# A change to a kernel

A Trainium2 kernel in raw Bass. Each change is traced through the code before it is run; then its result is given, and at the end why.

## The inputs

From the reference program:

~~~python
D_MODEL = 2048
BATCH = 1
SEQ = 512
DEPTH = 1
DEC_BATCH = 8
DEC_SEQ = 1
PAST_LEN = 4096
PAGE_SIZE = 128
MIX_WIDTH = D_MODEL
POOL_WIDTH = D_MODEL // 4
POOL_WINDOWS = (2, 4, 8, 16)
POOL_GROUPS = len(POOL_WINDOWS)
POOL_GROUP_DIM = POOL_WIDTH // POOL_GROUPS
POOL_STATE = max(POOL_WINDOWS) - 1
CONV_WIDTH = D_MODEL // 4
CONV_K = 3
ATT_WIDTH = MIX_WIDTH - POOL_WIDTH - CONV_WIDTH
HEAD_DIM = 128
N_HEADS = ATT_WIDTH // HEAD_DIM
D_FF = ((8 * D_MODEL // 3 + 255) // 256) * 256
FFN_K = 3
QBLOCK = 128
EPS = 1e-6
D_IN = POOL_WIDTH + 3 * CONV_WIDTH + 3 * ATT_WIDTH + N_HEADS
kernel_name = "hybrid_pool_conv_fox_step"
_drawn_inputs = setup_inputs
def setup_inputs(seed: int = 0) -> dict:
    key = jax.random.key(seed)
    ks = jax.random.split(key, 32)
    f32 = jnp.float32
    n_pages = PAST_LEN // PAGE_SIZE
    n_used = DEC_BATCH * n_pages
    n_pool = n_used + max(1, n_used // 4)
    nrm = lambda k, shape: jax.random.normal(k, shape, f32)
    perm = jax.random.permutation(ks[0], n_pool)[:n_used]
    page_table = perm.reshape(DEC_BATCH, n_pages).astype(jnp.int32)
    return {
        "x_prompt": nrm(ks[1], (BATCH, SEQ, D_MODEL)),
        "x_sample": nrm(ks[2], (DEC_BATCH, DEC_SEQ, D_MODEL)),
        "cache_k": nrm(ks[3], (DEPTH, n_pool, PAGE_SIZE, N_HEADS, HEAD_DIM)),
        "cache_v": nrm(ks[4], (DEPTH, n_pool, PAGE_SIZE, N_HEADS, HEAD_DIM)),
        "cache_logf": jax.nn.log_sigmoid(2.5 + nrm(ks[5], (DEPTH, n_pool, PAGE_SIZE, N_HEADS))),
        "state_pool": nrm(ks[6], (DEPTH, DEC_BATCH, POOL_STATE, POOL_WIDTH)),
        "state_conv": nrm(ks[7], (DEPTH, DEC_BATCH, CONV_K - 1, CONV_WIDTH)),
        "state_ffn": nrm(ks[8], (DEPTH, DEC_BATCH, FFN_K - 1, D_FF)),
        "page_table": page_table,
        "norm1_g": 1.0 + 0.05 * nrm(ks[9], (DEPTH, D_MODEL)),
        "w_in": nrm(ks[10], (DEPTH, D_MODEL, D_IN)) * D_MODEL ** -0.5,
        "b_f": jax.random.uniform(ks[11], (DEPTH, N_HEADS), f32, 1.0, 4.0),
        "pool_w": nrm(ks[12], (DEPTH, POOL_GROUPS, POOL_GROUP_DIM, POOL_GROUP_DIM)) * POOL_GROUP_DIM ** -0.5,
        "pool_scale": 1.0 + 0.05 * nrm(ks[13], (DEPTH, POOL_WIDTH)),
        "conv_w": nrm(ks[14], (DEPTH, CONV_K, CONV_WIDTH)) * CONV_K ** -0.5,
        "q_norm_g": 1.0 + 0.05 * nrm(ks[15], (DEPTH, HEAD_DIM)),
        "k_norm_g": 1.0 + 0.05 * nrm(ks[16], (DEPTH, HEAD_DIM)),
        "out_norm_g": 1.0 + 0.05 * nrm(ks[17], (DEPTH, MIX_WIDTH)),
        "w_o": nrm(ks[18], (DEPTH, MIX_WIDTH, D_MODEL)) * MIX_WIDTH ** -0.5,
        "norm2_g": 1.0 + 0.05 * nrm(ks[19], (DEPTH, D_MODEL)),
        "w_up": nrm(ks[20], (DEPTH, D_MODEL, 2 * D_FF)) * D_MODEL ** -0.5,
        "ffn_conv_w": nrm(ks[21], (DEPTH, FFN_K, D_FF)) * FFN_K ** -0.5,
        "ffn_conv_b": 0.02 * nrm(ks[22], (DEPTH, D_FF)),
        "w_down": nrm(ks[23], (DEPTH, D_FF, D_MODEL)) * D_FF ** -0.5,
    }
def setup_inputs(seed=0):
    import zlib
    import numpy as np
    out = dict(_drawn_inputs(seed))
    spreads = {}
    factors = {'pool_scale': 2.98, 'ffn_conv_b': 7.335}
    for name, (base, spread) in spreads.items():
        noise = np.random.default_rng([zlib.crc32(name.encode()), seed]).standard_normal(out[name].shape)
        drawn = base * np.exp(spread * noise) if base else spread * noise
        out[name] = __import__('jax').numpy.asarray(drawn.astype(out[name].dtype))
    for name, factor in factors.items():
        out[name] = (out[name] * factor).astype(out[name].dtype)
    return out
~~~

## The kernel

This version passes the check below. Parts that the changes do not touch are left out, as marked.

~~~python
import concourse.bass as bass
import numpy as np
from concourse import mybir
from contextlib import ExitStack
F32 = mybir.dt.float32
F32R = mybir.dt.float32r
I32 = mybir.dt.int32
ALU = mybir.AluOpType
ACT = mybir.ActivationFunctionType
AX = mybir.AxisListType
P = 128
D_MODEL = 2048
SEQ = 512
DEC = 8
T = SEQ + DEC
HALF = T // 2
HEADS = 8
HD = 128
PAST = 4096
PAGES = PAST // P
# ... lines 21 to 23 left out
D_FF = 5632
KT = D_MODEL // P
FT = D_FF // P
FG = 4
GROUPS = FT // FG
EPS = 1e-6
SCALE = HD ** -0.5
MASKED = -1e30
T_U, T_B, T_C, T_X, T_Q, T_K, T_V, T_F = 0, 4, 8, 12, 16, 24, 32, 40
G1, G2, GO, PS, CW, QG, KG, FW, FB = 0, 16, 32, 48, 52, 64, 65, 66, 198
PARAM_ROWS = 66
RAW = 4096
CHUNK = 1024
RING = 4
# ... lines 38 to 60 stand in the diff
            done += take
            at += 1
# ... lines 63 to 69 stand in the diff
LAST = V_END[-1]
assert LAST + 4 < SLOTS
def value_places():
    slot_of = {n: s for s, pages in VALUES.items() for n in pages}
    places, held, loads = [], {}, [0] * RING + [DEC * PAGES // RING] * RING
    for n in range(DEC * PAGES):
        b = n % (2 * RING if K_END[-1] < slot_of[n] < TAIL else RING)
        loads[b] += 1
        places.append((b, loads[b], held.get(b, -1)))
        held[b] = n
    return places, max(held.get(b, -1) for b in range(RING, 2 * RING)), loads
# ... lines 81 to 87 stand in the diff
class Count:
    def __init__(self, sem):
        self.sem, self.base, self.n = sem, 0, 0
    def inc(self, ins):
        ins.then_inc(self.sem, 1)
        self.n += 1
        return ins
    def value(self):
        return self.base + self.n
    def loop(self, i, start, per):
        self.base, self.n = i * per + start, 0
    def after(self, value):
        self.base, self.n = value, 0
def hybrid_layer_kernel(nc, a, o):
    ctx = ExitStack()
    with ctx:
# ... lines 104 to 115 left out
        kring = r1[:, 0:RING * 1024].rearrange("p (s n) -> p s n", s=RING)
        vring = r1[:, KT * T - RING * 1024:KT * T].rearrange("p (s n) -> p s n", s=RING)
        with nc.sbuf_tensor("t_auxW", [P, 2 * RAW], F32) as auxW:
            pass
        wraw = sb("wraw", [P, 2, RAW])
# ... lines 121 to 135 left out
        ptr = sb("ptr", [1, DEC * PAGES], I32)
        pti = sb("pti", [P, 2], I32)
        fraw = sb("fraw", [P, KT, HEADS])
        S = sb("S", [P, PAGES, HEADS])
        pr = sb("pr", [P, PAGES, HEADS])
# ... lines 141 to 147 left out
        maxall = sb("maxall", [P, DEC, HEADS])
# ... lines 149 to 181 left out
        rsx, rsq = maxall[:, 0, :], denall[0:DEC, 0, :]
# ... lines 183 to 186 left out
        ps = ctx.enter_context(nc.psum_tensor("ps", [P, 8, 512], F32))
# ... lines 188 to 203 left out
        w_loaded = [sem(f"weights_loaded{j}") for j in range(2)]
# ... lines 205 to 214 left out
        k_loaded = [sem(f"k_page_loaded{j}") for j in range(RING)]
        v_loaded = [sem(f"v_page_loaded{j}") for j in range(RING)]
# ... lines 217 to 220 left out
        c_se, c_mx, c_dg, c_sub, c_p, c_ps = sems(
# ... lines 222 to 232 left out
        h_stored = [[sem(f"head_{n}_stored{j}") for j in range(2)] for n in ("values", "keys")]
# ... lines 234 to 242 left out
        y_norm = sem("sample_norm_step")
        res_loaded, x2_ready, x2_moved = sems("residual_loaded x2_ready x2_moved")
        ws_full, ws_kept, ws_tr = sems("sample_out_full sample_out_kept sample_out_transposed")
# ... lines 246 to 261 left out
        R_Q, R_IN, R_O, R_F = 0, 4, 20, 28
# ... lines 263 to 266 left out
        PRIME = RING
        (Y_SQ, Y_TOT, Y_RED, Y_LOG, Y_RS, Y_N, YA_SQ, YA_TOT, YA_RED, YA_LOG, YA_RS, YA_N, Y_O1, Y_O2, Y_O3, Y_OUT,
# ... lines 269 to 291 left out
        cz = auxL[:, 3328:3842]
        krs = auxL[0:DEC, 0:1024]
        vrs = auxL[0:DEC, 1024:2048]
        ymix = aux1[:, :].rearrange("p (k t) -> p k t", k=KT)
        sets = [aux0[:, 3584 * b:3584 * (b + 1)] for b in range(2)]
        qkv = [x[:, 0:1536].rearrange("p (c t) -> p c t", c=3) for x in sets]
        sqs = [x[:, 1536:2560].rearrange("p (c t) -> p c t", c=2) for x in sets]
        krow = [x[:, 2560:3072] for x in sets]
        vrow = [x[:, 3072:3584] for x in sets]
        crow = aux0[0:HEADS, 7168:7680]
        cmh = aux0[0:HEADS, 7680:8192]
        at = [0, P, 3 * P, 6 * P, 10 * P]
        probs2 = [auxL[:, at[i]:at[i + 1]] for i in range(4)]
# ... lines 305 to 312 stand in the diff
        def conv_slot(s):
            g, j = divmod(s - MIX0 - 1, 3)
            return g if j == 0 and 0 <= g < CONV_T else None
        def x2(t):
            if t < 8:
                return xT[:, t, 0:SEQ]
            at = 4096 + (t - 8) * SEQ if t < 14 else (t - 14) * SEQ
            return work[:, at:at + SEQ]
        abuf = work[:, 4160:5204].rearrange("p (s t) -> p s t", s=2)
        cv = work[:, 5204:6244].rearrange("p (s t) -> p s t", s=2)
        fcur = work[:, 6244:6260].rearrange("p (j i) -> p j i", j=4)
        stfT = work[:, 6260:6964].rearrange("p (s f) -> p s f", s=2 * DEC)
        ast = work[:, 6964:7404].rearrange("p (s f) -> p s f", s=DEC + 2)
# ... lines 326 to 342 left out
        def _(pool):
# ... lines 344 to 359 left out
            tv = tri.rearrange("p (a c) -> p a c", c=PAGES)
            cst.inc(pool.affine_select(out=tv, in_=tv, compare_op=ALU.is_ge, fill=0.0, base=PAGES - 1,
                                       pattern=[[PAGES, P // PAGES], [0, PAGES]], channel_multiplier=-1))
# ... lines 363 to 371 left out
            sv = sel.rearrange("p (a c) -> p a c", c=PAGES)
            cst.inc(pool.affine_select(out=sv, in_=sv, compare_op=ALU.is_equal, fill=0.0, base=0,
                                       pattern=[[-1, DEC], [0, PAGES]], channel_multiplier=1))
# ... lines 375 to 396 left out
            def value_loads(pages):
                pages = [n for n in pages if V_PLACES[n][0] < RING]
                numbers = [pool.value_load(ptr[0:1, n:n + 1], min_val=0, max_val=N_POOL - 1) for n in pages]
                for n, g in zip(pages, numbers):
                    b, _, held = V_PLACES[n]
                    pool.wait_ge(v_used, held + 1 + PRIME)
                    pool.dma_start(vring[:, b, :],
                                   v_pages[bass.ds(g, 1), :, :].rearrange("a p n -> (a p) n")).then_inc(v_loaded[b], 16)
            for s in range(SLOTS):
                value_loads(VALUES.get(s, []))
                if s == MIX0 + 12:
                    sample_stores()
            for i in range(RING):
                pool.wait_ge(v_used, DEC * PAGES + i + 1)
                pool.dma_start(vring[:, i, :], w_o_v[:, 10 + i // 2, 1024 * (i % 2):1024 * (i % 2 + 1)])\
                    .then_inc(v_loaded[i], 16)
# ... lines 413 to 423 left out
        def _(sp):
# ... lines 425 to 429 left out
            def rows(lo, n, ap):
                at, row = (0, lo) if lo < P else (lo // P, lo % P)
                sp.dma_start(pv[row:row + n, at * P:(at + 1) * P], ap).then_inc(prow_loaded, 16)
# ... lines 433 to 453 left out
            def load_raw(n, slot, source, col, k=KT, width=2 * P):
                if n >= 2:
                    sp.wait_ge(w_lo, n * 4 - 4)
                if R_O + 2 <= n <= R_F + 1:
                    sp.wait_ge(ws_full, n - R_O - 1)
                sp.dma_start(wraw[:, slot, :].rearrange("p (k n) -> p k n", k=k),
                             source[:, :, bass.ds(col, width)]).then_inc(w_loaded[slot], 16)
# ... lines 461 to 467 left out
            def page(ring, pages, loads, used, g, r, p):
                sp.wait_ge(used, r * PAGES + (p + 1))
                sp.dma_start(ring[:, p % RING, :],
                             pages[bass.ds(g, 1), :, :].rearrange("a p n -> (a p) n")).then_inc(loads[p % RING], 16)
# ... lines 472 to 477 left out
            def load_q(r):
                if r >= 2:
                    sp.wait_ge(k_used, (r - 1) * PAGES + PRIME)
                sp.dma_start(qcur[r % 2], scrq[r:r + 1, :].broadcast_to([P, HEADS * HD])).then_inc(q_loaded[r % 2], 16)
            def weights(s):
                n, late = divmod(s + 7, 4)
                if late == 0 and 3 <= n < R_O:
# ... lines 485 to 489 left out
            for s in range(KEY0, SLOTS):
                weights(s)
                for r in range(2, DEC):
                    if s == K_END[r - 1] - 4:
                        load_q(r)
                if s in (HEAD0 + 14, HEAD0 + 18):
                    m = (s - HEAD0 - 14) // 4
# ... lines 497 to 500 left out
                    load_raw(R_O + m, m, w_o_v, 2 * m * P)
                if s == TAIL:
                    sp.wait_ge(k_used, DEC * PAGES + PRIME)
# ... lines 504 to 515 left out
                for n, g in zip(kp, kg):
                    page(kring, k_pages, k_loaded, k_used, g, *divmod(n, PAGES))
                vp = [n for n in VALUES.get(s, []) if V_PLACES[n][0] >= RING]
                vg = [number(n) for n in vp]
                for n, g in zip(vp, vg):
                    b, _, held = V_PLACES[n]
                    if held < 0:
                        sp.wait_ge(k_used, DEC * PAGES + PRIME)
                    else:
                        sp.wait_ge(v_used, held + 1 + PRIME)
                    sp.dma_start(kring[:, b - RING, :],
                                 v_pages[bass.ds(g, 1), :, :].rearrange("a p n -> (a p) n")).then_inc(k_loaded[b - RING], 16)
                n, late = divmod(s - OUT0 + 6, 4)
                if late == 0 and 2 <= n < 8:
                    load_raw(R_O + n, n % 2, w_o_v, 2 * n * P)
# ... lines 531 to 536 left out
            sp.dma_start(wraw[:, 1, :].rearrange("p (k n) -> p k n", k=2), out_rows(8)).then_inc(w_loaded[1], 16)
            sp.wait_ge(v_used, DEC * PAGES + PRIME)
            sp.dma_start(strows, a["state_ffn"].rearrange("l b j (t n) -> t (l b j) n", n=P)).then_inc(g_states, 16)
            sp.wait_ge(w_lo, 4 * R_F + 4)
            sp.dma_start(wraw[:, 0, :].rearrange("p (k n) -> p k n", k=2), out_rows(12)).then_inc(w_loaded[0], 16)
            sp.wait_ge(y_norm, Y_O1)
            sp.dma_start(wraw[:, 1, :].rearrange("p (k n) -> p k n", k=2), out_rows(14)).then_inc(w_loaded[1], 16)
# ... lines 544 to 548 left out
            def down(i, n, slot, m):
                sp.wait_ge(w_lo, n * 4 - 4)
                rows_ = w_down_v[:, bass.ds(i * FG, FG), 1024 * m:1024 * (m + 1)]
                sp.dma_start(wraw[:, slot, :].rearrange("p (k n) -> p k n", k=FG), rows_).then_inc(w_loaded[slot], 16)
# ... lines 553 to 580 left out
        def _(pe):
# ... lines 582 to 594 left out
            for i in range(16):
                j, g = divmod(i, 4)
# ... lines 597 to 615 left out
            def sample_q(n):
                pe.wait_ge(w_loaded[n % 2], 16 * (n // 2 + 1))
                if n == 0:
                    pe.wait_ge(q_step, Q_X)
                for k in range(KT):
                    lane = 32 * (k % 4)
                    last = mm(ps[lane:lane + DEC, 7 - n // 2, 256 * (n % 2):256 * (n % 2 + 1)], xsn[:, k, :],
                              wraw[:, n % 2, 256 * k:256 * (k + 1)], k < 4, k >= KT - 4)
# ... lines 624 to 642 left out
            def products(s, u, kt):
                k = kt % 8
                block_h = wh[:, s, k * P:(k + 1) * P]
                block_l = wl[:, s, k * P:(k + 1) * P]
                for w, x in ((block_h, xh), (block_h, xl), (block_l, xh)):
                    for b in range(2):
                        last = mm(ps[:, 2 * u + b, 0:HALF], w, x[:, kt, b * HALF:(b + 1) * HALF],
                                  kt == 0 and w is block_h and x is xh, kt == KT - 1 and w is block_l)
                return last
            def first_tiles(g, t, normed, us, before=None):
                for u in us:
                    pe.wait_ge(acc_free[u], t)
                for kt in range(KT):
                    half = kt // 8
                    if before is not None:
                        before(kt)
                    pe.wait_ge(n_lo, normed + kt + 1)
                    if kt % 8 == 0:
                        pe.wait_ge(w_lo, g + 2 * us[-1] + half + 1)
                    for u in us:
                        last = products(2 * u + half, u, kt)
                        if u == 0 and kt == 7:
# ... lines 665 to 676 left out
            def biases_full(ns):
                pe.wait_ge(e_bias, 1)
                for i in ns:
                    if i >= 2:
                        pe.wait_ge(e_kept, i - 1)
                    for n in range(4):
                        c, h = divmod(4 * i + n, HEADS)
# ... lines 684 to 699 left out
            def value_page(r, p):
                b, load, _ = V_PLACES[r * PAGES + p]
                pe.wait_ge((v_loaded + k_loaded)[b], 16 * load)
                buf = vring[:, b, :] if b < RING else kring[:, b - RING, :]
                for c in range(2):
                    lane = 32 * (2 * (p % 2) + c)
                    last = mm(ps[lane:lane + HEADS, 4, :], Eb[:, r * PAGES + p, :], buf[:, c * 512:(c + 1) * 512],
                              p < 2, p >= PAGES - 2)
                last.then_inc(v_used, 1)
            def value_pages(pages):
                for n in pages:
                    r, p = divmod(n, PAGES)
                    if p == 0:
                        pe.wait_ge(c_p, r + 1)
                        if r:
                            pe.wait_ge(o_rows, r)
                        else:
                            pe.wait_ge(o_zero, 1)
                    value_page(r, p)
            def misc(s):
                if s not in MISC_N:
# ... lines 721 to 734 stand in the diff
                    for h in range(HEADS):
                        last = mm(ps[:, 7, 144 + h:145 + h], osb[:, (h % 4) * P:(h % 4 + 1) * P], quad[:, h:h + 1])
                last.then_inc(m_written, 1)
            def states():
                for b in range(2):
                    pe.wait_ge(acc_free[b], CHUNKS // 4 + 1)
                pe.wait_ge(p_states, 48)
                for g in range(POOL_G):
                    tr(ps[:, 0, g * 120:(g + 1) * 120], strow[:, g * P:(g + 1) * P], 120)
                    last = tr(ps[:, 1, g * 16:(g + 1) * 16], cstrow[:, g * P:(g + 1) * P], 16)
                last.then_inc(p_tr, 1)
                pe.wait_ge(s_sq, 1)
                mm(ps[:, 6, 0:64], ones[:, :], sm[:, :, :].rearrange("p h b -> p (h b)")).then_inc(s_sum, 1)
# ... lines 748 to 792 left out
            def head(h, stage):
                b = h % 2
                if stage == 0:
                    rows_of(h, 0)
                if stage == 1:
                    pe.wait_ge(h_sq, h + 1)
                    if h:
                        pe.wait_ge(h_done, h)
                        pe.wait_ge(h_pC, 4 * h)
                    else:
                        pe.wait_ge(s_pd, 2)
                    mm(ps[:, 6, :], ones[:, :], sqs[b][:, 0, :])
                    mm(ps[:, 2, :], ones[:, :], sqs[b][:, 1, :]).then_inc(h_sum, 1)
                if stage == 2:
                    pe.wait_ge(h_cm, h + 1)
                    pe.wait_ge(h_ln, h + 1)
                    for i in range(4):
                        s = scores_ps(i)
                        mm(s, ones[0:HEADS, :], cmh[:, 0:(i + 1) * P], True, False)
                        last = mm(s[:, i * P:(i + 1) * P], ident[:, :], cmask[:, :], False, False)
                    last.then_inc(h_bias, 1)
                if stage == 3:
                    pe.wait_ge(h_qk, h + 1)
                    for i in range(4):
                        last = mm(scores_ps(i), qkv[b][:, 0, i * P:(i + 1) * P], qkv[b][:, 1, 0:(i + 1) * P], False, True)
                    last.then_inc(h_S, 1)
                    rows_of(h, 1)
                if stage == 5:
                    pe.wait_ge(h_pn, h + 1)
                    pe.wait_ge(h_e, h + 1)
                    for i in range(4):
                        for k in range(i + 1):
                            last = tr(scores_ps(i)[:, k * P:(k + 1) * P], probs2[i][:, k * P:(k + 1) * P], P)
                        last.then_inc(h_pT, 1)
                if stage == 6:
                    pe.wait_ge(h_pC, 4 * h + 4)
                    pe.wait_ge(h_rowsC, 2 * h + 2)
                    for k in range(4):
                        last = mm(ps[:, 6, k * P:SEQ], vrow[b][:, k * P:(k + 1) * P], pT[:, k, k * P:SEQ], k == 0, k == 3)
                    last.then_inc(h_O, 1)
            def out_chunk(c, at, pages):
                t, half = divmod(c, 2)
                u = t % 2
                if half == 0:
                    pe.wait_ge(acc_free[u], CHUNKS // 4 + 1 + t // 2)
                if c == 2:
                    pe.wait_ge(x_rb, 3)
                pe.wait_ge(w_lo, CHUNKS + c + 1)
                for k in range(8):
                    kt = 8 * half + k
                    if c < 2:
                        pe.wait_ge(x_lo, kt + 1)
                    block_h = wh[:, c % 4, k * P:(k + 1) * P]
                    block_l = wl[:, c % 4, k * P:(k + 1) * P]
                    for w, x in ((block_h, xh), (block_h, xl), (block_l, xh)):
                        last = mm(ps[:, 2 * u, :], w, x[:, kt, 0:SEQ], kt == 0 and w is block_h and x is xh,
                                  kt == KT - 1 and w is block_l)
                    if k == 7:
                        last.then_inc(w_used, 1)
                    if k == at:
                        value_pages(pages)
            def sample_out(n):
                pe.wait_ge(w_loaded[n % 2], 16 * ((R_O + n) // 2 + 2))
                if n:
                    pe.wait_ge(ws_kept, n)
                else:
                    pe.wait_ge(y_norm, Y_N)
                for k in range(8):
                    lane = 32 * (k % 4)
                    last = mm(ps[lane:lane + DEC, 5, 0:256], gS[:, k * DEC:(k + 1) * DEC],
                              wraw[:, n % 2, 256 * k:256 * (k + 1)], k < 4, k >= 4)
                last.then_inc(ws_full, 1)
            def sample_out_columns(n):
                pe.wait_ge(ws_kept, n + 1)
                for j in range(2):
                    at = (2 * n + j) * DEC
                    last = mm(ps[:, 6, at:at + DEC], wtmp[:, j * P:(j + 1) * P], lane8[:, :])
                last.then_inc(ws_tr, 1)
            def sample_out_attention(k0, rows):
                for k in (k0, k0 + 1):
                    for c in range(4):
                        last = mm(ps[32 * c:32 * c + DEC, 5, :], gS[:, k * DEC:(k + 1) * DEC], rows(k - k0, c),
                                  k == 8, k == KT - 1)
                return last
# ... lines 877 to 886 left out
            for s in range(2, SLOTS):
                late = VALUES.get(s, [])
                if s < CHUNKS:
# ... lines 890 to 902 left out
                    tails()
                if s == 9:
                    biases_full((0, 1))
                if s == 10:
                    biases_full((2, 3))
                if s == 16:
                    pe.wait_ge(q_step, QO_SQ)
                    mm(ps[:, 6, 0:64], ones[:, :], sm[:, :, :].rearrange("p h b -> p (h b)")).then_inc(q_step, 1)
                if s == CHUNKS:
                    states()
                if s in (CHUNKS + 2, CHUNKS + 3):
                    sample_rows(s - CHUNKS - 2)
                if s in (MIX0 + 5, MIX0 + 11):
# ... lines 916 to 927 stand in the diff
                    pe.wait_ge(x_log, 2)
                    pe.wait_ge(y_norm, Y_SQ)
                    mm(ps[:, 5, 0:64], ones[:, :], sqS[:, 0:64]).then_inc(y_norm, 1)
                if s == TAIL:
                    pe.wait_ge(h_rowsC, 2 * HEADS)
                    mix_totals((2,))
                if s == LAST + 2:
# ... lines 935 to 955 stand in the diff
                            .then_inc(y_norm, 1)
                    if (u, kt) == (0, 10):
                        pe.wait_ge(w_loaded[1], 16 * (R_O // 2 + 7))
                        sample_out_attention(14, lambda k, c: wraw[:, 1, 2048 * k + 512 * c:2048 * k + 512 * (c + 1)])\
                            .then_inc(y_norm, 1)
                    if (u, kt) == (0, 13):
                        pe.wait_ge(y_norm, Y_OUT)
                        for t in range(KT):
                            last = mm(ps[:, 7, 256 + t * DEC:256 + (t + 1) * DEC], osb[:, (t % 4) * P:(t % 4 + 1) * P],
                                      ident[:, 32 * (t // 4):32 * (t // 4) + DEC])
                        last.then_inc(y_norm, 1)
                    if (u, kt) == (1, 0):
                        pe.wait_ge(y_norm, Y2_SQ)
# ... lines 969 to 973 left out
                for b in range(2):
                    if b:
                        pe.wait_ge(y_norm, Y2_LO)
                    for u in range(2):
# ... lines 978 to 980 left out
                        for kt in range(KT):
                            if b == 0:
                                between(u, kt)
                                if u == 0:
                                    pe.wait_ge(n_lo, KT + kt + 1)
                            c, k = divmod(kt, 8)
                            block_h = wh[:, 2 * u + c, k * P:(k + 1) * P]
                            block_l = wl[:, 2 * u + c, k * P:(k + 1) * P]
                            for w, x in ((block_h, xh), (block_h, xl), (block_l, xh)):
                                last = mm(ps[:, 2 * u + b, 0:HALF], w, x[:, kt, b * HALF:(b + 1) * HALF],
                                          kt == 0 and w is block_h and x is xh, kt == KT - 1 and w is block_l)
# ... lines 992 to 997 left out
            def down(i, c0, t0, after=None):
                g = i * 24 + 4 * R_F
                for c in range(8):
# ... lines 1001 to 1003 left out
                    for m in range(2):
                        pe.wait_ge(acc_free[m], i * 12 + (t0 + c + 1))
                        for k in range(FG):
                            at = k * 256 + m * P
                            block_h = wh[:, c % 4, at:at + P]
                            block_l = wl[:, c % 4, at:at + P]
# ... lines 1010 to 1041 left out
        def _(act):
# ... lines 1043 to 1050 left out
            for i in range(0, 16, 2):
                j, g = divmod(i, 4)
# ... lines 1053 to 1076 left out
            def heads(group):
                lo, hi, _, _ = norm_groups[group]
                for t in range(lo, hi):
# ... lines 1080 to 1086 left out
                    if group == 0 and t in (3, 6):
                        head(0, 2 + t // 6)
# ... lines 1089 to 1096 left out
            def raw_chunk(c, down):
                raw, q = wraw[:, (c // 4) % 2, :], c % 4
                if down:
                    return raw.rearrange("p (k n) -> p k n", k=FG)[:, :, q * 256:(q + 1) * 256]
                m, half = divmod(q, 2)
# ... lines 1102 to 1104 left out
            def head(g, c, down=False):
                if c % 4 == 0:
                    n = g // 4 + c // 4
                    late = 0 if n <= R_F else (n % 2) + 1
                    act.wait_ge(w_loaded[n % 2], 16 * (n // 2 + 2 + late))
                act.wait_ge(w_used, g + (c + 1))
                copy(blocks(wh, c, down), raw_chunk(c, down)).then_inc(w_hi, 1)
# ... lines 1112 to 1121 left out
            head(0, 0)
            head(0, 1)
# ... lines 1124 to 1151 left out
            def load_pools():
                act.wait_ge(w_lo, CHUNKS)
# ... lines 1154 to 1159 left out
            def load_mixers():
                act.wait_ge(w_used, 4 + CHUNKS)
# ... lines 1162 to 1197 left out
            def prompt_head(h, stage):
                b = h % 2
                if stage == 0:
                    act.wait_ge(h_loaded[b], 16 * (h // 2 + 1))
                    act.activation(sqs[b], qkv[b][:, 0:2, :], ACT.Square).then_inc(h_sq, 1)
                    head_rows(h, 0)
                if stage == 1:
                    act.wait_ge(h_sum, h + 1)
                    act.activation(sqs[b][:, 0, :], ps[:, 6, :], ACT.Ln, bias=epsc[:, :], scale=1.0 / HD)
                    act.activation(sqs[b][:, 1, :], ps[:, 2, :], ACT.Ln, bias=epsc[:, :], scale=1.0 / HD)\
                       .then_inc(h_ln, 1)
                    act.wait_ge(h_ln, h + 1)
                    act.activation(sqs[b], sqs[b], ACT.Exp, scale=-0.5).then_inc(h_rs, 1)
                    if h:
                        act.wait_ge(h_done, h)
                        mix_square(7 + h, 7 + h)
                if stage == 3:
                    head_rows(h, 1)
                if stage == 4:
                    act.wait_ge(h_mx, h + 1)
                    if h == 0:
                        act.wait_ge(r_stored, 96)
                        act.wait_ge(v_done, CONV_T)
                    for i in range(4):
                        last = act.activation(probs2[i], scores_ps(i), ACT.Exp, bias=nmax[:, i:i + 1],
                                              accum_out=rsum[:, i:i + 1])
                    last.then_inc(h_e, 1)
                    if h + 2 < HEADS:
                        act.wait_ge(h_rowsF, 2 * h + 2)
                        load_head(h + 2)
                if stage == 5:
                    for i in range(4):
                        act.wait_ge(h_pT, 4 * h + i + 1)
                        copy(pT[:, 0:i + 1, i * P:(i + 1) * P],
                             scores_ps(i).rearrange("p (k t) -> p k t", t=P)).then_inc(h_pC, 1)
                if stage == 6:
                    act.wait_ge(h_O, h + 1)
                    copy(ymix[:, 8 + h, 0:SEQ], ps[:, 6, :]).then_inc(h_done, 1)
# ... lines 1236 to 1250 left out
            for s in range(SLOTS):
                if s + 4 < CHUNKS:
                    head(0, s + 4)
                if s == CHUNKS - 4:
                    load_pools()
                if s == CHUNKS:
                    load_mixers()
                if s % 2 and s < CHUNKS:
# ... lines 1259 to 1263 left out
                for n in {9: (0, 1), 10: (2, 3)}.get(s, ()):
                    act.wait_ge(e_full, n + 1)
                    c, h = divmod(4 * n, HEADS)
# ... lines 1267 to 1270 left out
                if s == CHUNKS:
# ... lines 1272 to 1275 left out
                if s in (CHUNKS + 2, CHUNKS + 3):
                    rows_out(s - CHUNKS - 2)
                if s in (MIX0 + 5, MIX0 + 11):
                    rows_out((s - MIX0 - 5) // 3 + 2)
                    rows_out((s - MIX0 - 5) // 3 + 3)
                g = pool_slot(s - 1)
                if g is not None:
                    pool_out(g)
                g = conv_slot(s - 1)
                if g is not None:
                    act.wait_ge(p_y, 2 * g + 1)
                    mix_square(2 * g, g)
                    act.wait_ge(v_done, g + 1)
# ... lines 1289 to 1297 stand in the diff
                    if s == EARLY + 2:
                        for n in range(2):
                            act.wait_ge(h_stored[n][0], 16 * 4)
                    for t in (2 * (s - EARLY - 2), 2 * (s - EARLY - 2) + 1):
                        mix_head(t)
                if s == EARLY + 6:
                    act.wait_ge(y_norm, Y_RED)
                    act.activation(rsS[:, 0:2, :], rsS[:, 0:2, :], ACT.Ln, bias=epsc[:, :], scale=1.0 / 512).then_inc(y_norm, 1)
                    act.wait_ge(y_norm, Y_LOG)
                    act.activation(rsS[:, 0:2, :], rsS[:, 0:2, :], ACT.Exp, scale=-0.5).then_inc(y_norm, 1)
                if s == TAIL:
                    act.wait_ge(h_done, HEADS)
                    act.wait_ge(x_lo, 8)
                    mix_square(15, 15)
                    head(0, CHUNKS)
                    mix_rstds((2,))
                    head(0, CHUNKS + 1)
                    for n in range(2):
                        act.wait_ge(h_stored[n][1], 16 * 4)
                if s == TAIL + 1:
                    for t in range(8, 12):
                        mix_head(t)
                    head(0, CHUNKS + 2)
                    for t in range(12, 16):
                        mix_head(t)
                    head(0, CHUNKS + 3)
                if s >= OUT0:
                    c = s - OUT0
                    head(0, CHUNKS + c + 4)
                    if c % 2 == 0 and c >= 2:
                        out_square(c // 2 - 1)
                    if c % 4 == 2:
# ... lines 1330 to 1333 left out
                        copy(wtmp, ps[:, 5, 0:256]).then_inc(ws_kept, 1)
                if s == LAST + 2:
                    act.wait_ge(s_e, 1)
                    act.activation(t3b, t3b, ACT.Exp).then_inc(s_x, 1)
                    act.activation(t3c, t3c, ACT.Exp).then_inc(s_x, 1)
                if s == LAST + 3:
                    act.wait_ge(y_norm, YA_RED)
                    act.activation(rsS[:, 2, :], rsS[:, 2, :], ACT.Ln, bias=epsc[:, :], scale=1.0 / 1024).then_inc(y_norm, 1)
                    act.wait_ge(y_norm, YA_LOG)
                    act.activation(rsS[:, 2, :], rsS[:, 2, :], ACT.Exp, scale=-0.5).then_inc(y_norm, 1)
                if s in V_LAST:
                    r = V_LAST[s]
                    act.wait_ge(v_used, (r + 1) * PAGES + PRIME)
# ... lines 1347 to 1354 stand in the diff
            out_square(KT - 1)
            rstds((1,))
            heads(1)
            act.wait_ge(y_norm, Y2_RED)
            act.activation(rsS[:, 0, :], rsS[:, 0, :], ACT.Ln, bias=epsc[:, :], scale=1.0 / D_MODEL).then_inc(y_norm, 1)
            act.wait_ge(y_norm, Y2_LOG)
            act.activation(rsS[:, 0, :], rsS[:, 0, :], ACT.Exp, scale=-0.5).then_inc(y_norm, 1)
            act.wait_ge(y_norm, Y2_N)
            copy(xh[:, :, SEQ:T], gS.rearrange("p (k b) -> p k b", k=KT)).then_inc(y_norm, 1)
            act.wait_ge(g_tr, 1)
            act.wait_ge(x2_moved, 32)
            copy(stfT[:, 0:11, :], ps[:, 6, 0:484].rearrange("p (s f) -> p s f", f=FT)).then_inc(g_stT, 1)
            copy(stfT[:, 11:16, :], ps[:, 7, 0:220].rearrange("p (s f) -> p s f", f=FT)).then_inc(g_stT, 1)
            def ffn(i, us, first_down):
                g = i * 24 + 4 * R_F
                for u in us:
                    for c in (2 * u, 2 * u + 1):
                        head(g, 4 + c, down=first_down is not None and 4 + c >= first_down)
# ... lines 1373 to 1385 left out
                if first_down == 20:
                    for c in range(8):
                        head(g, 24 + c, down=c < 4)
                elif first_down is not None:
# ... lines 1390 to 1393 left out
                    for c in range(4):
                        head(g, first_down + 4 + c, down=True)
# ... lines 1396 to 1403 left out
        def _(dve):
# ... lines 1405 to 1419 left out
            for i in range(1, 16, 2):
                j, g = divmod(i, 4)
# ... lines 1422 to 1461 left out
            def raw_chunk(c, down):
                raw, q = wraw[:, (c // 4) % 2, :], c % 4
                if down:
                    return raw.rearrange("p (k n) -> p k n", k=FG)[:, :, q * 256:(q + 1) * 256]
                m, half = divmod(q, 2)
# ... lines 1467 to 1539 left out
            def key_page(r, p):
                dve.wait_ge(k_loaded[p % RING], r * (16 * PAGES // RING) + 16 * (p // RING + 1))
                dve.wait_ge(k_used, r * PAGES + (p + PRIME))
                if p == 0:
                    dve.wait_ge(q_loaded[r % 2], 16 * (r // 2 + 1))
                for h in range(HEADS):
                    last = dve.tensor_tensor_reduce(
                        out=junk[:, h * HD:(h + 1) * HD], in0=kring[:, p % RING, h * HD:(h + 1) * HD],
                        in1=qcur[r % 2][:, h * HD:(h + 1) * HD], scale=SCALE, scalar=0.0, op0=ALU.mult, op1=ALU.add,
                        accum_out=S[:, p, h:h + 1])
                last.then_inc(k_used, 1)
            def softmax(s):
                if s - 1 in K_LAST:
                    r = K_LAST[s - 1]
                    dve.wait_ge(k_used, r * PAGES + (PAGES + PRIME))
                    scored = Eb[:, r * PAGES:(r + 1) * PAGES, :]
                    tt(scored, S[:, :, :], scored, ALU.add).then_inc(c_se, 1)
                    dve.wait_ge(c_se, r + 1)
                    dve.tensor_reduce(mx8[:, :], scored.rearrange("p g h -> p h g"), AX.X, ALU.max).then_inc(c_mx, 1)
# ... lines 1559 to 1571 stand in the diff
                    last = dve.tensor_copy(ocomb[:, r:r + 1, :], ps[:, 7:8, 144:152])
# ... lines 1573 to 1587 stand in the diff
            def sample_keys(j):
                kv = projS[:, T_K:T_K + HEADS, :]
                if j == 0:
                    dve.wait_ge(tile_kept, 40)
                    tt(sm[:, :, :], kv, kv, ALU.mult).then_inc(s_sq, 1)
                if j == 1:
                    dve.wait_ge(s_rs, 1)
                    dve.scalar_tensor_tensor(kSn[:, :, :], kv, par[:, KG:KG + 1], sm[:, :, :], ALU.mult, ALU.mult)\
                       .then_inc(s_kn, 1)
                    dve.wait_ge(s_kn, 1)
                    tt(t3[0], qS[:, :, :], kSn[:, :, :], ALU.mult).then_inc(s_pd, 1)
                if j == 2:
                    dve.wait_ge(s_sc, 1)
                    dve.tensor_scalar(t3[1], ps[:, 6, 64:128].rearrange("p (h b) -> p h b", h=HEADS), SCALE, None,
                                      ALU.mult).then_inc(s_pd, 1)
            def pool_part(g):
                if g == 0:
                    dve.wait_ge(w_used, 4 + CHUNKS)
# ... lines 1606 to 1655 left out
            def prompt_head(h, stage):
                b = h % 2
                if stage == 0:
                    if h == 0:
                        dve.wait_ge(d_loaded, 16)
                    else:
                        dve.wait_ge(h_bias, h)
                    dve.tensor_scalar(cmh, crow, ident[0:HEADS, h:h + 1], -1.0, ALU.mult, ALU.mult).then_inc(h_cm, 1)
                if stage == 2:
                    if h:
                        mix_sum(7 + h, 2)
                    dve.wait_ge(h_rs, h + 1)
                    for n, g in enumerate((qgs[:, :], par[:, KG:KG + 1])):
                        last = dve.scalar_tensor_tensor(qkv[b][:, n, :], qkv[b][:, n, :], g, sqs[b][:, n, :],
                                                        ALU.mult, ALU.mult)
                    last.then_inc(h_qk, 1)
                if stage == 4:
                    dve.wait_ge(h_S, h + 1)
                    for i in range(4):
                        last = dve.tensor_reduce(nmax[:, i:i + 1], scores_ps(i), AX.X, ALU.max, negate=True)
                    last.then_inc(h_mx, 1)
                if stage == 5:
                    dve.wait_ge(h_e, h + 1)
                    dve.reciprocal(rsum[:, :], rsum[:, :]).then_inc(h_ri, 1)
                    dve.wait_ge(h_ri, h + 1)
                    for i in range(4):
                        last = dve.tensor_scalar(probs2[i], probs2[i], rsum[:, i:i + 1], None, ALU.mult)
                    last.then_inc(h_pn, 1)
# ... lines 1684 to 1701 left out
            def sample_mix():
                hb = [t[:, :, :].rearrange("p b h -> p h b") for t in (maxall, denall, ocomb)]
# ... lines 1704 to 1732 left out
            def out_tile(t):
                u = t % 2
                dve.wait_ge(w_used, 4 + CHUNKS + 2 * t + 2)
                dve.wait_ge(res_loaded, 64)
                tt(x2(t), ps[:, 2 * u, :], x2(t), ALU.add).then_inc(acc_free[u], 1)
                dve.wait_ge(acc_free[u], CHUNKS // 4 + 2 + t // 2)
                dve.sem_inc(x2_ready, 1)
            def out_sum(t):
                add_square(1, t % 2, KT + t)
            for s in range(SLOTS):
                softmax(s)
                if s == 6:
                    page_sums()
                if s == 8:
                    page_biases()
                if s == 14:
                    value_lanes()
# ... lines 1750 to 1758 stand in the diff
                    key_page(*kp[0])
                if s + 4 < CHUNKS:
                    weight_rest(0, s + 4)
                if pool_slot(s) is not None:
                    pool_part(pool_slot(s))
                g = conv_slot(s)
                if g is not None:
                    conv_part(g)
                g = conv_slot(s - 2)
                if g is not None:
                    mix_sum(2 * g, 0)
                    mix_sum(2 * g + 1, 1)
                if s == EARLY + 1:
                    sample_squares(0, 8)
                if EARLY + 2 <= s < EARLY + 6:
                    mix_pair(2 * (s - EARLY - 2))
                if s == EARLY + 5:
                    sample_sums(0, 2, Y_TOT)
                if s == TAIL:
                    mix_sum(15, 2)
                    dve.wait_ge(h_O, HEADS)
                    weight_rest(0, CHUNKS)
                    weight_rest(0, CHUNKS + 1)
                    sample_scale(0, 2, Y_RS)
                if s == TAIL + 1:
                    mix_pair(8)
                    mix_pair(10)
                    weight_rest(0, CHUNKS + 2)
                    mix_pair(12)
                    mix_pair(14)
                    weight_rest(0, CHUNKS + 3)
                if s == OUT0 + 2:
                    step(dve, seq, dve.memset(sumsq[1], 0.0))
                if s >= OUT0:
                    c = s - OUT0
                    weight_rest(0, CHUNKS + c + 4)
# ... lines 1795 to 1829 left out
            def conv(i, tile, n, u):
                dve.wait_ge(acc_free[n], i * 12 + (T_FF // 2 + u // 2 + 2))
                A = abuf[:, n, :]
                at = tile % FG
                w = [fcur[:, j, at:at + 1] for j in range(3)]
                old = stcur.rearrange("p (b j) f -> p b j f", j=2)[:, :, :, at]
# ... lines 1836 to 1915 left out
~~~

## The check

Each version is built for the chip and then run in the instruction-level simulator with its race detector on. The run must end, and the outputs must be finite and agree with the reference within bounds. A version can fail by a data race, a semaphore race, a deadlock, NaN or inf, wrong values, a read of memory that it has not written, or a refusal by the build. The simulator fills memory that was never written with NaN and refuses most reads of bytes that still belong to an earlier tile.

## Change 1, to the kernel above

~~~diff
--- before.py
+++ after.py
@@ -38,23 +38,25 @@
 CHUNKS = 80
 MIX0 = CHUNKS + 1
 HEAD0 = MIX0 + 12
-HSTEP = 7
-TAIL = HEAD0 + HEADS * HSTEP
+STAGES = 7
+HSTEP = 6
+TAIL = HEAD0 + (HEADS - 1) * HSTEP + STAGES
 KEY0 = 2
 K_RATE = 2
 def page_slots():
     keys, values, k_end, v_end = {}, {}, [], []
+    slots = [s for s in range(KEY0, TAIL) if not MIX0 < s <= HEAD0]
     for n in range(DEC * PAGES):
-        keys.setdefault(KEY0 + n // K_RATE, []).append(n)
+        keys.setdefault(slots[n // K_RATE], []).append(n)
     for r in range(DEC):
-        k_end.append(KEY0 + (PAGES * (r + 1) - 1) // K_RATE)
+        k_end.append(slots[(PAGES * (r + 1) - 1) // K_RATE])
     at = 0
     for r in range(DEC):
-        at = max(at, k_end[r] + 4)
+        at = max(at, k_end[r] + 6)
         done = 0
         while done < PAGES:
-            rate = ((2 if at % 2 == 0 else 0) if at < CHUNKS else (2 if at % 3 else 0) if at < k_end[-1] else
-                    (4 if at % 2 == 0 else 2))
+            rate = ((2 if at % 2 == 0 else 0) if at < CHUNKS else (2 if at % 3 else 0) if HEAD0 < at < k_end[-1] else
+                    (4 if at % 3 else 2))
             take = min(rate, PAGES - done)
             if take:
                 values[at] = [r * PAGES + done + i for i in range(take)]
@@ -63,7 +65,7 @@
         v_end.append(at - 1)
     return keys, values, k_end, v_end
 KEYS, VALUES, K_END, V_END = page_slots()
-EARLY = TAIL - HSTEP
+EARLY = TAIL - STAGES
 OUT0 = TAIL + 1
 OUT_CHUNKS = 32
 SLOTS = OUT0 + OUT_CHUNKS
@@ -81,7 +83,7 @@
 V_PLACES, V_WIDE, V_LOADS = value_places()
 K_LAST = {s: r for r, s in enumerate(K_END)}
 V_LAST = {s: r for r, s in enumerate(V_END)}
-MISC = sorted({s + d for s in K_END for d in (1, 2, 4)} | {s + 1 for s in V_END})
+MISC = sorted({s + d for s in K_END for d in (2, 4, 7)} | {s + 1 for s in V_END})
 MISC_N = {s: n + 1 for n, s in enumerate(MISC)}
 def tile_at(t):
     return T_Q + t if t < 8 else t - 8 + ((t - 8) // 16) * 8
@@ -305,8 +307,8 @@
         pT = auxL[:, 1280:3328].rearrange("p (k t) -> p k t", k=4)
         def scores_ps(i):
             return ps[:, (6, 0, 1, 2)[i], 0:(i + 1) * P]
-        def head_slot(s):
-            return divmod(s - HEAD0, HSTEP) if HEAD0 <= s < TAIL else None
+        def head_stages(s):
+            return [(h, s - HEAD0 - h * HSTEP) for h in range(HEADS) if 0 <= s - HEAD0 - h * HSTEP < STAGES]
         def pool_slot(s):
             g, j = divmod(s - MIX0, 3)
             return g if j == 0 and 0 <= g < POOL_G else None
@@ -721,14 +723,14 @@
                     return
                 if MISC_N[s] > 1:
                     pe.wait_ge(m_read, MISC_N[s] - 1)
-                if s - 1 in K_LAST:
-                    pe.wait_ge(c_mx, K_LAST[s - 1] + 1)
+                if s - 2 in K_LAST:
+                    pe.wait_ge(c_mx, K_LAST[s - 2] + 1)
                     last = tr(ps[0:HEADS, 7, 0:P], mx8[:, :], P)
-                if s - 2 in K_LAST:
-                    pe.wait_ge(c_dg, K_LAST[s - 2] + 1)
+                if s - 4 in K_LAST:
+                    pe.wait_ge(c_dg, K_LAST[s - 4] + 1)
                     last = mm(ps[:, 7, P:P + HEADS], ones[0:HEADS, :], diag[:, :])
-                if s - 4 in K_LAST:
-                    pe.wait_ge(c_ps, K_LAST[s - 4] + 1)
+                if s - 7 in K_LAST:
+                    pe.wait_ge(c_ps, K_LAST[s - 7] + 1)
                     last = mm(ps[:, 7, 136:144], ones[:, :], ps8[:, :])
                 if s - 1 in V_LAST:
                     pe.wait_ge(o_rows, V_LAST[s - 1] + 1)
@@ -916,12 +918,13 @@
                     state_rows((s - MIX0 - 5) // 6)
                 if pool_slot(s - 1) is not None:
                     pool_mix(pool_slot(s - 1))
-                at_head = head_slot(s)
+                at_head = head_stages(s)
                 if len(late) == 4:
                     value_pages(late[:2])
                     late = late[2:]
-                if at_head and at_head[1] != 5:
-                    head(*at_head)
+                for h, stage in at_head:
+                    if stage != 5:
+                        head(h, stage)
                 if s in (EARLY, EARLY + 2):
                     mix_totals(((s - EARLY) // 2,))
                 if s == EARLY + 4:
@@ -935,21 +938,21 @@
                     pe.wait_ge(y_norm, YA_SQ)
                     mm(ps[:, 3, 64:128], ones[:, :], sqS[:, 64:128]).then_inc(y_norm, 1)
                 value_pages(late)
-                if at_head and at_head[1] == 5:
-                    head(*at_head)
+                for h, stage in at_head:
+                    if stage == 5:
+                        head(h, stage)
                 misc(s)
+            pe.wait_ge(y_norm, YA_N)
+            pe.wait_ge(ws_kept, 8)
+            pe.wait_ge(w_loaded[1], 16 * (R_O // 2 + 6))
+            sample_out_attention(8, lambda k, c: wraw[:, 1, 2048 * k + 512 * c:2048 * k + 512 * (c + 1)])
+            for i in range(RING):
+                pe.wait_ge(v_loaded[i], 16 * (V_LOADS[i] + 1))
+            sample_out_attention(10, lambda k, c: vring[:, 2 * k + c // 2, 512 * (c % 2):512 * (c % 2 + 1)])\
+                .then_inc(y_norm, 1)
             norm(1)
             def first_ffn_tiles(g):
                 def between(u, kt):
-                    if (u, kt) == (0, 1):
-                        pe.wait_ge(y_norm, YA_N)
-                        pe.wait_ge(ws_kept, 8)
-                        pe.wait_ge(w_loaded[1], 16 * (R_O // 2 + 6))
-                        sample_out_attention(8, lambda k, c: wraw[:, 1, 2048 * k + 512 * c:2048 * k + 512 * (c + 1)])
-                        for i in range(RING):
-                            pe.wait_ge(v_loaded[i], 16 * (V_LOADS[i] + 1))
-                        sample_out_attention(10, lambda k, c: vring[:, 2 * k + c // 2, 512 * (c % 2):512 * (c % 2 + 1)])\
-                            .then_inc(y_norm, 1)
                     if (u, kt) == (0, 5):
                         pe.wait_ge(w_loaded[0], 16 * (R_F // 2 + 3))
                         sample_out_attention(12, lambda k, c: wraw[:, 0, 2048 * k + 512 * c:2048 * k + 512 * (c + 1)])\
@@ -1289,9 +1292,9 @@
                     if g + 2 < CONV_T:
                         load_conv(g + 2)
                     mix_square(2 * g + 1, 4 + g)
-                at_head = head_slot(s)
-                if at_head:
-                    prompt_head(*at_head)
+                at_head = head_stages(s)
+                for h, stage in at_head:
+                    prompt_head(h, stage)
                 if s in (EARLY + 1, EARLY + 3):
                     mix_rstds(((s - EARLY) // 2,))
                 if EARLY + 2 <= s < EARLY + 6:
@@ -1347,8 +1350,8 @@
                     if r:
                         act.wait_ge(m_written, MISC_N[V_END[r - 1] + 1])
                     copy(osb, ps[:, 4, :]).then_inc(o_rows, 1)
-                if s - 3 in K_LAST:
-                    r = K_LAST[s - 3]
+                if s - 5 in K_LAST:
+                    r = K_LAST[s - 5]
                     act.wait_ge(c_sub, r + 1)
                     probs = Eb[:, r * PAGES:(r + 1) * PAGES, :]
                     act.activation(probs, probs, ACT.Exp).then_inc(c_p, 1)
@@ -1559,13 +1562,13 @@
                 last = None
                 if s - 1 in MISC_N:
                     dve.wait_ge(m_written, MISC_N[s - 1])
-                if s - 2 in K_LAST:
+                if s - 3 in K_LAST:
                     last = dve.tensor_reduce(mx1[:, :], ps[0:HEADS, 7, 0:P], AX.X, ALU.max)
-                if s - 3 in K_LAST:
-                    r = K_LAST[s - 3]
-                    last = dve.tensor_copy(maxall[:, r:r + 1, :], ps[:, 7:8, P:P + HEADS])
                 if s - 5 in K_LAST:
                     r = K_LAST[s - 5]
+                    last = dve.tensor_copy(maxall[:, r:r + 1, :], ps[:, 7:8, P:P + HEADS])
+                if s - 8 in K_LAST:
+                    r = K_LAST[s - 8]
                     last = dve.tensor_copy(denall[:, r:r + 1, :], ps[:, 7:8, 136:144])
                 if s - 2 in V_LAST:
                     r = V_LAST[s - 2]
@@ -1573,15 +1576,15 @@
                 if last is not None:
                     last.then_inc(m_read, 1)
                     dve.wait_ge(m_read, MISC_N[s - 1])
-                if s - 2 in K_LAST:
+                if s - 3 in K_LAST:
                     dve.tensor_scalar(diag[:, :], ident[0:HEADS, 0:HEADS], mx1[:, :], None, ALU.mult).then_inc(c_dg, 1)
-                if s - 3 in K_LAST:
-                    r = K_LAST[s - 3]
+                if s - 5 in K_LAST:
+                    r = K_LAST[s - 5]
                     scored = Eb[:, r * PAGES:(r + 1) * PAGES, :]
                     tt(scored, scored, maxall[:, r:r + 1, :].broadcast_to([P, PAGES, HEADS]),
                        ALU.subtract).then_inc(c_sub, 1)
-                if s - 4 in K_LAST:
-                    r = K_LAST[s - 4]
+                if s - 6 in K_LAST:
+                    r = K_LAST[s - 6]
                     dve.wait_ge(c_p, r + 1)
                     dve.tensor_reduce(ps8[:, :], Eb[:, r * PAGES:(r + 1) * PAGES, :].rearrange("p g h -> p h g"), AX.X, ALU.add).then_inc(c_ps, 1)
             t3 = [t.rearrange("p (h b) -> p h b", h=HEADS) for t in (t3p, t3o, t3a, t3b, t3c)]
@@ -1750,9 +1753,9 @@
                 if s in (16, 18):
                     own_q((s - 16) // 2)
                 kp = [divmod(n, PAGES) for n in KEYS.get(s, [])]
-                at_head = head_slot(s)
-                if at_head:
-                    prompt_head(*at_head)
+                at_head = head_stages(s)
+                for h, stage in at_head:
+                    prompt_head(h, stage)
                 if s in (CHUNKS, CHUNKS + 2, CHUNKS + 3):
                     sample_keys(max(0, s - CHUNKS - 1))
                 if kp:
~~~

### Trace

1. Hunks in order.
 - Constants: `STAGES = 7`, `HSTEP = 6`, a new `TAIL`; key slots skip MIX0+1..HEAD0; values start at `k_end[r] + 6`; rates change.
 - `EARLY = TAIL - STAGES`.
 - `MISC` uses K+2, K+4, K+7 (PSUM bank 7, `m_written`, `m_read`).
 - `head_slot` becomes `head_stages`, a list.
 - PE `misc`: the three bank 7 steps move to K+2, K+4, K+7.
 - PE heads: loops over the list; stage 5 stays after the values.
 - PE attention rows 8..11 (bank 5, `wraw[:, 1]`, `vring`) move from `between` (0,1) to before `norm(1)`.
 - ACT: heads loop; exp moves to K+5.
 - DVE: reads move to K+3, K+5, K+8; `diag`, subtract and `ps8` to K+3, K+5, K+6; heads loop.

2. Key slots. MIX0 = 81, HEAD0 = 93, TAIL = 93+42+7 = 142. `slots` is 2..141 without 82..93: 140-12 = 128 entries. Indices reach 255//2 = 127, which is slot 141, so no index error. K_END = 17, 33, 49, 65, 81, 109, 125, 141.

3. Value slots by hand.
 - r0 starts at 23 (rate 0), then even slots 24..54.
 - r1: 56..78 gives 24 pages, then 80: 4, 81: 2, 82: 2. End 82.
 - r2: 83..92 gives 4,2,4,4,2,4,4,2,4,2 = 32. End 92.
 - r3: 93 gives 2, then pairs where `at % 3`; end 115. r4: 116..139.
 - r5: 140: 2, 141: 2, then 4,4,2,4,4,2,4,4; end 149. r6 ends at 159, r7 at 169.
 
 LAST = 169, OUT0 = 143, SLOTS = 175. The assert 173 < 175 holds. LAST+3 = 172 lies inside the ACT loop.

4. Does the wide ring still work? `K_END[-1] < slot_of[n] < TAIL` is 141 < s < 142, never true. Every page has b = n%4 and load n//4+1, up to 64. `V_WIDE` is -1 because no page is held in b = 4..7. The final `v_loaded[i]` wait is 16*65, met by the extra `w_o_v` load. SP at TAIL waits `k_used` 260 = 4+256, and DVE's last key slot is 141. Other uses of `V_WIDE` are left out.

5. MISC slots: 19,21,24, 35,37,40, 51,53,56, 67,69,72, 83,85,88, 111,113,116, 127,129,132, 143,145,148, and 55, 83, 93, 116, 140, 150, 160, 170. Shared: 83 (K4+2 with V1+1) and 116 (K5+7 with V3+1). At 83 PE writes columns 0:128 and 144:152 and increments once. DVE at 84 reads both, puts `m_read` on the last, and waits `MISC_N[83]`. `diag` follows that wait. Numbers agree on each side.

6. Softmax chain for r=0, K=17. DVE 18: `c_mx`. PE 19 waits it. DVE 20 waits `m_written`, reads, makes `c_dg`. PE 21 waits it. DVE 22 copies `maxall`, waits `m_read`, subtracts, `c_sub`. ACT 22 exp, `c_p`. DVE 23 waits `c_p`, writes `ps8`. PE 24 waits `c_ps`. DVE 25 copies `denall`. First values at 24 wait `c_p` 1. For r=7: 142, 143, 144, 145, 146, 147, 148, 149, all inside the loop. No engine waits for a later slot of another.

7. Is `S` overwritten early? Keys of r+1 start at K+1 on DVE after `softmax`, whose tt is followed by `dve.wait_ge(c_se, r + 1)`. `mx8` is rewritten many slots after `m_written` was waited.

8. Values across rows. PE 83 waits `o_rows` 2; ACT 82 waits `v_used` 68 and `m_written` of slot 55, then copies. PE 93 waits `o_rows` 3 from ACT 92, which needs slot 83's misc. PE 116 waits ACT 115, which needs slot 93's misc. No cycle. Pool's ring wait at 83..92 needs only page n-4, which PE consumes earlier.

9. Shared head slots. At 99: PE head(0,6), then head(1,0); ACT prompt_head(0,6), then (1,0); DVE (0,6) does nothing printed, then (1,0). ACT's `h_O` comes from PE's preceding call. DVE's `cmh` write waits `h_bias` 1, from PE stage 2 at 95. The per-engine order of stages is the old one. PE stage 1 at 100 waits `h_done` 1 before writing bank 6, which closes the reuse after stage 6. Head h uses set h%2, so stage 6's `vrow` is in the other set. Bodies of `rows_of` and `head_rows` are left out; their relative order is unchanged.

10. Last head: 135..141, with head 6 stage 6 at 135 = EARLY. PE calls `mix_totals((0,))` after both. ACT at 137 still waits `h_stored[n][0]` 64, and head 6's stage 3 is at 132. The key stream now ends at 141, after EARLY, where formerly it ended at 129, before it. Does sample work at EARLY+1 write key scratch (`junk`, `qcur`, `S`)? `S` is a tensor of its own; the definitions of `sqS`, `gS` and `qcur` are left out, so no failure follows.

11. SP: `load_q(r)` at K_END[r-1]-4, for r=6 at 105, waits `k_used` 5*32+4, the end of row 4 at slot 81. It is met. The load for r=7 comes at 121 and needs row 5, done at 109.

12. The moved attention block. All its waits move with it: `YA_N`, `ws_kept` 8, `w_loaded[1]`, four `v_loaded`. `w_loaded[1]` needs 16*16: sample_out(7) waits 15 loads, and `out_rows(8)` is the sixteenth. Pool's loads need `v_used` up to 260, which PE reaches by 169. `YA_N` needs PE at 171, ACT at 172 and then DVE; the DVE line is left out, though the assert on LAST+4 fits a step at 173, in the loop. `out_rows(14)` waits `Y_O1`, which now comes earlier; it replaces `wraw[:, 1]` only after PE's reads. The `y_norm` order YA_N, then Y_O1, is kept.

13. Bank 5: does `norm(1)` write it? The attention group opens at k == 8 and stays open to k == 15. The Trainium skill's PSUM page states that a first matmul clears the bits of the whole bank on the 32-partition quadrants it writes, so a total written across all partitions of bank 5 between would destroy the sum. The body of `norm` is left out. Formerly the `ws_kept` 8 wait guarding bank 5 stood after `norm(1)`, which points to another bank. It is a hint, not proof.

14. Weighing. Slots, counters and the softmax chain agree. No printed line gives a cycle, race or bad index. The riskiest new access is the bank 5 group left open across `norm(1)`; its entry is closed by `pe.wait_ge(ws_kept, 8)`, its middle rests on an unprinted bank choice. Second is the overlap of keys with the EARLY sample work. The forecast is a pass, with wrong values as the main alternative.

Verdict before the run: it passes the check (chance of passing: 69 in 100).

### Result

The version passed the check. It also gave the right result on a Trainium2 chip.

## Why change 1 passed

A near version deadlocked:

~~~text
DeadlockException: Deadlock detected!
simulate(): machine quiescent with 9 timeline(s) still parked — deadlock:
  Core 0: ACT waits for PE, PE waits for ACT.
  Core 0: ACT is stuck at I-32191 (Activation, kernel.py:1048): weight_chunk_used (Sem126) is 7 and must be >= 8. PE I-8569 (Matmult, kernel.py:585) would add 1, but comes 66 instructions after I-8500, where PE is stuck; 372 more instructions would add to it.
  Core 0: PE is stuck at I-8500 (EventSemaphore, just before kernel.py:585): sample_norm_step (Sem226) is 0 and must be >= 12. ACT I-33053 (Activation, kernel.py:1308) would add 1, but comes 520 instructions after I-32191, where ACT is stuck; 196 more instructions would add to it.
[cut]
~~~

From that version to this one:

~~~diff
--- before.py
+++ after.py
@@ -943,12 +943,12 @@
                         head(h, stage)
                 misc(s)
-                pe.wait_ge(y_norm, YA_N)
-                pe.wait_ge(ws_kept, 8)
-                pe.wait_ge(w_loaded[1], 16 * (R_O // 2 + 6))
-                sample_out_attention(8, lambda k, c: wraw[:, 1, 2048 * k + 512 * c:2048 * k + 512 * (c + 1)])
-                for i in range(RING):
-                    pe.wait_ge(v_loaded[i], 16 * (V_LOADS[i] + 1))
-                sample_out_attention(10, lambda k, c: vring[:, 2 * k + c // 2, 512 * (c % 2):512 * (c % 2 + 1)])\
-                    .then_inc(y_norm, 1)
+            pe.wait_ge(y_norm, YA_N)
+            pe.wait_ge(ws_kept, 8)
+            pe.wait_ge(w_loaded[1], 16 * (R_O // 2 + 6))
+            sample_out_attention(8, lambda k, c: wraw[:, 1, 2048 * k + 512 * c:2048 * k + 512 * (c + 1)])
+            for i in range(RING):
+                pe.wait_ge(v_loaded[i], 16 * (V_LOADS[i] + 1))
+            sample_out_attention(10, lambda k, c: vring[:, 2 * k + c // 2, 512 * (c % 2):512 * (c % 2 + 1)])\
+                .then_inc(y_norm, 1)
             norm(1)
             def first_ffn_tiles(g):
~~~

The easiest place to break is the moved attention block. PE takes its queue in order, so `pe.wait_ge(y_norm, YA_N)` may stand only after every PE instruction that the other engines need to reach `YA_N`. In this version the block is at function level, after `for s in range(2, SLOTS)`. PE has then issued its part at `LAST + 2` (slot 171), which ACT's step at `LAST + 3` (172) builds on, and all value pages, which Pool's `w_o` loads wait for. SP issues `out_rows(8)` before it waits for `w_lo` at `4 * R_F + 4`, and that load does not depend on later PE work.

The near version has the same lines one level deeper, inside the slot loop. Its message shows PE stuck with `sample_norm_step` 0 against 12, and `YA_N` is twelfth in the printed name list. ACT waits for `weight_chunk_used` 8 with 7 reached. By `act.wait_ge(w_used, g + (c + 1))` that is chunk 7, which `head(0, s + 4)` asks for at slot 3. PE therefore likely stopped at the end of its first trip, s = 2. The increment ACT needs is 66 instructions behind PE's wait. The rule is from the code and the message: an in-order engine must not wait for a count that depends on its own later instructions.

The trace in hindsight. The forecast was right. Step 12 decided it: it listed the waits that moved and placed the producers of `YA_N`, `w_loaded[1]` and `v_loaded` before the block. It named no producer for `ws_kept` 8, and its DVE part of `YA_N` was inferred.

Step 7 is false in "Keys of r+1 start at K+1" as a general claim: row 4 ends at 81 and row 5 starts at 94. The closing wait on `c_se` holds anyway.

The other slots, loads and counts recount correctly. Step 13 left `norm(1)`'s bank open because its body is not printed, and leaned on the old order as a hint. The passing values indicate that no harmful write to bank 5 falls inside the group. Step 10's scratch question and step 12's unprinted DVE part of `YA_N` rested on left-out lines too; the passing run answers both for this version.

To carry over. When a block with cross-engine waits is moved in an in-order engine's stream, check its loop level as well as its place, and confirm that every awaited count can be reached using only that engine's earlier instructions, on the first trip too.
